# A change to a kernel

A Trainium2 kernel in Tile. Each change is traced through the code before it is run; then its result is given, and at the end why.

## The inputs

From the reference program:

~~~python
D_MODEL = 1024
BATCH = 1
SEQ = 256
DEPTH = 2
HEAD_DIM = 64
ROPE_THETA = 10000.0
Q_BLOCK = 128
LN_EPS = 1e-5
NSA_HEADS = 8
NSA_KV_HEADS = 2
NSA_GROUP = NSA_HEADS // NSA_KV_HEADS
CMP_BLOCK = 32
CMP_STRIDE = 16
CMP_HIDDEN = 2 * HEAD_DIM
SLC_BLOCK = 64
SLC_TOPN = 16
WINDOW = 512
FORCE_BONUS = 1.0e4
MOBA_HEADS = 8
MOBA_BLOCK = 256
MOBA_TOPK = 3
MOBA_Q_BLOCK = 32
SB_HEADS = 16
N_GROUPS = 4
EXPERTS_PER_GROUP = 4
N_EXPERTS = N_GROUPS * EXPERTS_PER_GROUP
TOPK_IN_GROUP = 2
EXPERT_HIDDEN = 256
DEEPNORM_ALPHA = float((2 * DEPTH) ** 0.25)
DEEPNORM_BETA = float((8 * DEPTH) ** -0.25)
N_EVEN = (DEPTH + 1) // 2
N_ODD = DEPTH // 2
NSA_Q_W = NSA_HEADS * HEAD_DIM
NSA_KV_W = NSA_KV_HEADS * HEAD_DIM
NSA_GATE_W = 3 * NSA_HEADS
MOBA_W = MOBA_HEADS * HEAD_DIM
EVEN_WIDTHS = (NSA_Q_W, NSA_KV_W, NSA_KV_W, NSA_KV_W, NSA_KV_W, NSA_KV_W, NSA_KV_W,
               NSA_GATE_W, MOBA_W, MOBA_W, MOBA_W)
EVEN_IN_W = sum(EVEN_WIDTHS)
EVEN_OUT_W = NSA_Q_W + MOBA_W
~~~

The reference program's inputs, by name, type and shape:

~~~text
x: float32 [1, 256, 1024]
positions: int32 [1, 256]
ab_w_in: float32 [1, 1024, 2840]
ab_w_out: float32 [1, 1024, 1024]
nsa_cmp_pos_k: float32 [1, 32, 64]
nsa_cmp_pos_v: float32 [1, 32, 64]
nsa_cmp_w1_k: float32 [1, 2048, 128]
nsa_cmp_w2_k: float32 [1, 128, 64]
nsa_cmp_w1_v: float32 [1, 2048, 128]
nsa_cmp_w2_v: float32 [1, 128, 64]
sb_w_in: float32 [1, 1024, 3072]
sb_w_out: float32 [1, 1024, 1024]
ln_mix_g: float32 [2, 1024]
ln_mix_b: float32 [2, 1024]
ln_ffn_g: float32 [2, 1024]
ln_ffn_b: float32 [2, 1024]
moe_w_grp: float32 [2, 1024, 4]
moe_b_grp: float32 [2, 4]
moe_w_rt: float32 [2, 4, 1024, 4]
moe_b_rt: float32 [2, 4, 4]
moe_w_gate: float32 [2, 16, 1024, 256]
moe_w_up: float32 [2, 16, 1024, 256]
moe_w_down: float32 [2, 16, 256, 1024]
~~~

## The kernel

This version passes the check below. Parts that the changes do not touch are left out, as marked.

~~~python
from contextlib import ExitStack, contextmanager, nullcontext
import numpy as np
import concourse.bass as bass
import concourse.tile as tile
from concourse import mybir
from concourse.bass import ds
from concourse._compat import with_exitstack
F32 = mybir.dt.float32
F32R = mybir.dt.float32r
BF16 = mybir.dt.bfloat16
I32 = mybir.dt.int32
AF = mybir.ActivationFunctionType
OP = mybir.AluOpType
AX = mybir.AxisListType
S, D, NT, NCH = 256, 1024, 2, 8
# ... lines 16 to 28 left out
def trunk(ctx, tc, io):
    nc = tc.nc
    V, A, PE, G, SP = nc.vector, nc.scalar, nc.tensor, nc.gpsimd, nc.sync
# ... lines 32 to 34 left out
    wk = ctx.enter_context(tc.tile_pool(name="wk", bufs=1))
    sm = ctx.enter_context(tc.tile_pool(name="sm", bufs=2))
    pacc = ctx.enter_context(tc.tile_pool(name="pacc", bufs=4, space=PS))
    cur = {}
    last = {}
# ... lines 40 to 45 left out
    def acc():
        return pacc.tile([128, 512], F32, name="acc", tag="acc")
    def pmt():
        return cur["pm"].tile([128, 512], F32, name="pmt", tag="m", bufs=cur["mb"])
    def pst():
        return cur["pm"].tile([128, 512], F32, name="pst", tag="s", bufs=2)
    def xbuf(shape, dt, name):
        return wk.tile(shape, dt, name=name, tag="xbuf")
    def chunks(w):
        return w.rearrange("p (c n) -> p c n", c=NCH)
    def load_block(src, n=512, pieces=1):
        w = wtile("wb")[:, 0:NCH * n].rearrange("p (c n) -> p c n", c=NCH)
        k = NCH // pieces
# ... lines 59 to 67 left out
    wr = cst.tile([128, 2, NCH, 32], F32, name="wr")
    w2 = cst.tile([128, 2, HD], F32, name="w2")
    lnT = cst.tile([128, 2, NCH, 2], F32, name="lnT")
# ... lines 71 to 104 left out
    before = cst.tile([128, 4, 4], BF16, name="before")
    V.tensor_scalar(before, ij, 0.0, None, op0=OP.is_lt)
# ... lines 107 to 135 left out
        for cc in (c1, c2, c3):
            V.scalar_tensor_tensor(ang, kk, -cc, ang, op0=OP.mult, op1=OP.add)
        V.tensor_scalar(ang[:, :, 0:32], ang[:, :, 0:32], float(np.float32(np.pi / 2)), None, op0=OP.add)
        lim = 3.1415925
        V.tensor_scalar(ang, ang, lim, -lim, op0=OP.min, op1=OP.max)
        sc = sm.tile([128, NT, 64], F32, name="sincos", tag="kk", bufs=1)
        A.activation(sc, ang, AF.Sin)
        act_set("natural_log_exp_and_others")
        for r, f in ((0, 1.0), (1, HD ** -0.5)):
            for h in range(2):
                V.tensor_scalar(COS[:, r, :, h * 32:h * 32 + 32], sc[:, :, 0:32], f, None, op0=OP.mult)
                V.tensor_scalar(SIN[:, r, :, h * 32:h * 32 + 32], sc[:, :, 32:64], f if h else -f, None, op0=OP.mult)
    bsw = cst.tile([128, 2, 2, 20], F32, name="bsw")
    def router_consts():
        for l in range(2):
            p = pmt()
            for c in range(NCH):
                PE.matmul(p[0:2, 0:20], lnT[:, l, c], wr[:, l, c, 0:20], start=(c == 0), stop=(c == NCH - 1))
            rows = sm.tile([2, 20], F32, name="rrow")
            V.tensor_copy(rows, p[0:2, 0:20])
            for i in range(2):
                PE.matmul(p[:, 32 + 32 * i:52 + 32 * i], identf[0:2, i:i + 1].to_broadcast([2, 128]), rows, start=True, stop=True)
            V.tensor_tensor(bsw[:, l, 0], p[:, 32:52], bsw[:, l, 0], OP.add)
            V.tensor_copy(bsw[:, l, 1], p[:, 64:84])
            V.tensor_tensor(wr[:, l], wr[:, l], lnT[:, l, :, 1:2].to_broadcast([128, NCH, 32]), OP.mult)
    def split(dst_h, dst_l, src):
        A.activation(dst_h, src, AF.Copy)
        if len(src.shape) == 3 and src.shape[1] == 2:
            for i in range(2):
                V.tensor_tensor(dst_l[:, i], src[:, i], dst_h[:, i].bitcast(F32), OP.subtract)
        elif len(src.shape) == 2 and src.shape[1] > 512:
            for i in range(0, src.shape[1], 512):
                V.tensor_tensor(dst_l[:, i:i + 512], src[:, i:i + 512], dst_h[:, i:i + 512].bitcast(F32), OP.subtract)
        else:
            last["lo"] = V.tensor_tensor(dst_l, src, dst_h.bitcast(F32), OP.subtract).ins
    def split_w(pp, wv, cq, n, fine=False):
        wh = pp.tile([128, 2, 512], F32R, name="wh", tag="wh", bufs=3)
        wl = pp.tile([128, 2, 512], F32R, name="wl", tag="wl", bufs=3)
        if fine:
            for c in range(2):
                split(wh[:, c, 0:n], wl[:, c, 0:n], wv[:, 2 * cq + c])
        else:
            split(wh[:, :, 0:n], wl[:, :, 0:n], wv[:, 2 * cq:2 * cq + 2, :])
        return wh, wl
    def proj_nat(pp, wv, n, xh, xl, fine=False, between=None):
        a = [acc(), acc()]
        for cq in range(4):
            wh, wl = split_w(pp, wv, cq, n, fine and cq == 0)
            for t in range(NT):
                ts = slice(t * 128, t * 128 + 128)
                for c in range(2):
                    cc = 2 * cq + c
                    PE.matmul(a[t][:, :n], xh[:, cc, ts], wh[:, c, :n], start=(cc == 0), stop=False)
                    PE.matmul(a[t][:, :n], xl[:, cc, ts], wh[:, c, :n], start=False, stop=False)
                    PE.matmul(a[t][:, :n], xh[:, cc, ts], wl[:, c, :n], start=False, stop=(cc == NCH - 1))
            if between:
                between(cq)
        return a
    def room_ahead(name):
        return wp.tile([128, 4096], F32R, name=name, tag="w").rearrange("p (c n) -> p c n", c=NCH)
    def split_ahead_hi(w, wh, cqs):
# ... lines 197 to 219 stand in the diff
            wh, wl = split_w(pp, wv, cq, 512)
            for f in range(4):
                o = a[f // 2][:, (f % 2) * 256:(f % 2) * 256 + 256]
                fs = slice(f * 128, f * 128 + 128)
                for c in range(2):
                    cc = 2 * cq + c
                    PE.matmul(o, wh[:, c, fs], xh[:, cc], start=(cc == 0 and f % 2 == 0), stop=False, skip_group_check=True)
                    PE.matmul(o, wh[:, c, fs], xl[:, cc], start=False, stop=False, skip_group_check=True)
                    PE.matmul(o, wl[:, c, fs], xh[:, cc], start=False, stop=(cc == NCH - 1), skip_group_check=True)
            if between:
                between(cq)
        return a
    def proj_T_half(pp, wv, f2, xh, xl, between=None):
        a = acc()
        for k in range(2):
            wh, wl = (pp.tile([128, 2, 512], F32R, name=n, tag=n, bufs=3).rearrange("p a (b n) -> p (a b) n", b=2) for n in ("wh", "wl"))
            w = wv[:, 4 * k:4 * k + 4, f2 * 256:f2 * 256 + 256]
            A.activation(wh, w, AF.Copy)
            for i in range(0, 4, 2):
                V.tensor_tensor(wl[:, i:i + 2], w[:, i:i + 2], wh[:, i:i + 2].bitcast(F32), OP.subtract)
            for f in range(2):
                o = a[:, f * 256:f * 256 + 256]
                fs = slice(f * 128, f * 128 + 128)
                for c in range(4):
                    cc = 4 * k + c
                    PE.matmul(o, wh[:, c, fs], xh[:, cc], start=(cc == 0 and f == 0), stop=False, skip_group_check=True)
                    PE.matmul(o, wh[:, c, fs], xl[:, cc], start=False, stop=False, skip_group_check=True)
                    PE.matmul(o, wl[:, c, fs], xh[:, cc], start=False, stop=(cc == NCH - 1), skip_group_check=True)
            if between:
                between(k)
        return a
    def rope(dst, a, nh, t, isq):
        src = a.rearrange("p (h d) -> p h d", d=HD)
        cb = COS[:, isq, t, :]
        sb = SIN[:, isq, t, :]
        tmp = cur["pp"].tile([128, 8, HD], F32, name="ropetmp", tag="ropetmp", bufs=2)
        V.tensor_tensor(dst, src, cb.unsqueeze(1).to_broadcast([128, nh, HD]), OP.mult)
        V.tensor_tensor(tmp[:, :nh, 0:32], src[:, :, 32:64], sb[:, 0:32].unsqueeze(1).to_broadcast([128, nh, 32]), OP.mult)
        V.tensor_tensor(tmp[:, :nh, 32:64], src[:, :, 0:32], sb[:, 32:64].unsqueeze(1).to_broadcast([128, nh, 32]), OP.mult)
        V.tensor_tensor(dst, dst, tmp[:, :nh], OP.add)
    def transp4(srcs, dst, pool=None, dve=False):
        p = pool() if pool else pmt()
        for i, s_ in enumerate(srcs):
            last["T"] = PE.transpose(p[:, i * 128:i * 128 + 128], s_, identf).ins
        pv = p[:, :len(srcs) * 128].rearrange("p (n q) -> p n q", q=128)
        if isinstance(dst, tuple):
            split(dst[0], dst[1], pv)
        elif dve:
            last["C"] = V.tensor_copy(dst, pv).ins
        else:
            A.activation(dst, pv, AF.Copy)
    def keep_warm(n, src, pool):
        p = pool()
        for _ in range(n):
            PE.matmul(p[:, 0:256], identf, src.to_broadcast([128, 256]), start=True, stop=True)
    def load_ln(i, gb):
        for v, src in ((gb[:, 0], io["lng"]), (gb[:, 1], io["lnb"])):
            SP.dma_start(v, src[i:i + 1].to_broadcast([128, D]))
        return gb
    @contextmanager
    def after_ln():
        with tc.issue_after(last["A"]), tc.issue_after(last["V"]):
            yield
    def ln_sum(r, accs):
# ... lines 284 to 287 left out
        last["m"] = V.tensor_scalar(st[:, 2:3], st[:, 0:1], st[:, 1:2], -1.0 / D, op0=OP.add, op1=OP.mult).ins
        return st
    def ln_rstd(r, accs, st):
        nmu, ve, rs, nt = st[:, 2:3], st[:, 3:4], st[:, 4:5], st[:, 5:6]
        for h in range(2):
            last["S"] = A.activation(accs[h], r[:, h * 512:h * 512 + 512], AF.Square, bias=nmu, accum_out=st[:, 6 + h:7 + h]).ins
# ... lines 294 to 296 left out
        last["A"] = A.activation(rs, rs, AF.Exp, scale=-0.5).ins
        V.tensor_scalar(ve, ve, -0.5, None, op0=OP.mult)
        V.scalar_tensor_tensor(nt, ve, rs, rs, op0=OP.mult, op1=OP.mult)
        last["R"] = V.tensor_scalar(rs, nt, 1.5, rs, op0=OP.add, op1=OP.mult).ins
        return rs
    def ln_tile(t, r, accs, gb, u, done, warm=0, gap=None):
        gt, bt = gb[:, 0], gb[:, 1]
        with tc.issue_after(last["V"] if t else last["lo"]):
            st = ln_sum(r, accs)
        if warm:
            keep_warm(warm, st[:, 2:3], pmt)
        with (tc.issue_after(last["lo"]) if t else nullcontext()):
            last["u"] = V.scalar_tensor_tensor(u, r, st[:, 2:3], gt, op0=OP.add, op1=OP.mult).ins
        rs = ln_rstd(r, accs, st)
        if gap:
            gap()
        for h in range(2):
            hs = slice(h * 512, h * 512 + 512)
            last["V"] = V.scalar_tensor_tensor(r[:, hs], u[:, hs], rs, bt[:, hs], op0=OP.mult, op1=OP.add).ins
            done(h)
    def wo_split(wo, xo, c):
        wh, wl = xo[0][:, c % 4], xo[1][:, c % 4]
        split(wh, wl, wo[c // 4][:, c % 4])
        return wh, wl
    def out_proj(a, oc, w, t, first, last, hs_=range(2)):
        wh, wl = w
        ts = slice(t * 128, t * 128 + 128)
        for h in hs_:
            hs = slice(h * 512, h * 512 + 512)
            PE.matmul(a[t][h], oc[:, 0, ts], wh[:, hs], start=first, stop=False)
            PE.matmul(a[t][h], oc[:, 1, ts], wh[:, hs], start=False, stop=False)
            PE.matmul(a[t][h], oc[:, 0, ts], wl[:, hs], start=False, stop=last)
    def load_wo(src):
        ws = []
        for i in range(2):
            w = wtile("wo").rearrange("p (c n) -> p c n", c=4)
            SP.dma_start(w, src[i])
            ws.append(w)
        return ws
    def mk_xT_half(x, xT, t, g, pool=None, dve=False):
        cs_ = slice(4 * g, 4 * g + 4)
        ts = slice(t * 128, t * 128 + 128)
        if isinstance(xT, tuple):
            dst = xT[0][:, cs_, ts], xT[1][:, cs_, ts]
        elif isinstance(xT, list):
            dst = xT[g][:, :, ts]
        else:
            dst = xT[:, cs_, ts]
# ... lines 345 to 364 left out
    def ln_route(l, x, a, oT, wo, xo, rT, pool):
        ws = [wo_split(wo, xo, 4 + c) for c in range(4)]
        lg = sm.tile([128, NT, 20], F32, name="lg")
# ... lines 368 to 372 left out
        def logits(t):
            p = acc()
            for c in range(NCH):
# ... lines 376 to 383 left out
        def finish(t):
# ... lines 385 to 387 left out
            V.scalar_tensor_tensor(lg[:, t], q, rss[t], bsw[:, l, 0], op0=OP.mult, op1=OP.add)
# ... lines 389 to 401 left out
        with tc.issue_after(last["m"]):
            mk_xT(x, rT, 1, pool, 2)
            last["E"] = last["C"]
# ... lines 405 to 408 left out
        keep_warm(1, lg[:, 1, 0:1], pool)
        xhl = None
        if cur["sparse"]:
            xhl = xbuf([128, 2, NT, D], F32R, "xhl")
            A.activation(xhl[:, 0, 0], x[:, 0], AF.Copy)
            G.tensor_tensor(xhl[:, 1, 0], x[:, 0], xhl[:, 0, 0].bitcast(F32), OP.subtract)
        norm(1)
        return lg, xhl
    def ln_affine(x, gb):
        for t in range(NT):
            for i, op in enumerate((OP.mult, OP.add)):
                for h in range(2):
                    hs = slice(h * 512, h * 512 + 512)
                    V.tensor_tensor(x[:, t, hs], x[:, t, hs], gb[:, i, hs], op)
    def mixer0(x, after_proj):
        with psum_pool("pm0", 1) as pm, sb_pool("mix0") as wk0:
            cur["pm"] = pm
            cur["mb"] = 2
            return mixer0_(wk0, x, after_proj)
    def mixer0_(wk, x, after_proj):
        xr = wtile("xr")[:, 0:NCH * S].rearrange("p (c n) -> p c n", c=NCH)
        wv0 = wtile("wb").rearrange("p (c n) -> p c n", c=NCH)
        for k in (slice(0, 1), slice(1, 2), slice(2, 4), slice(4, 6), slice(6, 8)):
            SP.dma_start(xr[:, k], io["xT"][:, k])
            SP.dma_start(wv0[:, k], io["w0"][0][:, k])
        xhl = xbuf([128, 2, NCH, S], F32R, "xhl")
        xh, xl = xhl[:, 0], xhl[:, 1]
        for k in (slice(0, 1), slice(1, 2), slice(2, 4), slice(4, 6), slice(6, 8)):
            split(xh[:, k], xl[:, k], xr[:, k])
        rk = wk.tile([128, NT, 6, HD], F32, name="rk", tag="rk")
        vcn = wk.tile([128, NT, 128], F32, name="vcn", tag="vcn")
        kv = wk.tile([128, 4, S], F32, name="kv", tag="kmT")
# ... lines 441 to 443 left out
        qaT = wk.tile([128, 4, S], F32, name="qaT", tag="qaT")
        oT = {}
        def put_oT(c, o):
            oT[c] = wk.tile([128, 2, S], F32R, name="oT", tag="oT", bufs=6)
# ... lines 448 to 450 left out
        wv = load_block(io["w0"][1], pieces=2)
# ... lines 452 to 455 left out
        def softmax_T(scp, t, nb, PT, ptb, gate):
# ... lines 457 to 459 left out
            P = wk.tile([128, 2, S], F32, name="Pm", tag="Pm", bufs=3)
# ... lines 461 to 464 left out
            if gate is not None:
# ... lines 466 to 527 left out
        a = proj_nat(pp, wv0, 512, xh, xl, True)
# ... lines 529 to 533 left out
        wvq = load_block(io["w0"][2])
        a = proj_nat(pp, wv1, 280, xh, xl)
# ... lines 536 to 543 left out
        a = proj_nat(pp, wv, 512, xh, xl)
# ... lines 545 to 554 left out
        for kv, (src, off) in enumerate(((rk, None), (vcn, None))):
            Dt = wk.tile([128, 2, S], F32, name="Dt", tag="Dt")
# ... lines 557 to 613 left out
        for c in range(4):
            r = slice(32 * c, 32 * c + 32)
            A.activation(vcr[r, c], p[r, 0:128].rearrange("p (g d) -> p g d", g=2), AF.Copy)
        pcT = wk.tile([128, 2, S], F32, name="pcT", tag="pcT")
        scs = pmt()
        for t in range(NT):
            for p_ in range(4):
                o = (t * 4 + p_) * 32
                PE.matmul(scs[:, o:o + 32], qaT[:, p_, t * 128:t * 128 + 128], kcT.rearrange("p g n -> p (g n)"), start=True, stop=True)
        pc = wk.tile([128, 2, NT, 4, 32], F32, name="pc", tag="Dt")
        V.memset(pc, 0.0)
        s2 = sm.tile([128, 2, NT, 4, NCMP], F32, name="cs2", bufs=1)
        for hf in range(2):
            for t in range(NT):
                V.tensor_tensor(s2[:, hf, t], scs[:, t * 128:t * 128 + 128].rearrange("p (h f n) -> p h f n", f=2, n=16)[:, :, hf, 0:NCMP],
                                cmneg[:, t].unsqueeze(1).to_broadcast([128, 4, NCMP]), OP.add)
        m2 = sm.tile([128, 2, NT, 4], F32, name="cm2", bufs=1)
        V.tensor_reduce(m2, s2, AX.X, OP.max)
        s2f = s2.rearrange("p a t h n -> p (a t h) n")
        m2f = m2.rearrange("p a t h -> p (a t h)")
        V.tensor_tensor(s2f, s2f, m2f.unsqueeze(2).to_broadcast([128, 16, NCMP]), OP.subtract)
        A.activation(s2, s2, AF.Exp)
        for hf in range(2):
            V.tensor_tensor(s2[:, hf], s2[:, hf], cmok.unsqueeze(2).to_broadcast([128, NT, 4, NCMP]), OP.mult)
        V.tensor_reduce(m2, s2, AX.X, OP.add)
        V.tensor_scalar(m2, m2, 1e-30, None, op0=OP.max)
        V.reciprocal(m2, m2)
        for hf in range(2):
            V.tensor_tensor(m2[:, hf], m2[:, hf], g3[:, :, 4 * hf:4 * hf + 4, 0], OP.mult)
        for hf in range(2):
            for t in range(NT):
                V.tensor_tensor(pc[:, hf, t, :, 0:NCMP], s2[:, hf, t], m2[:, hf, t].unsqueeze(2).to_broadcast([128, 4, NCMP]), OP.mult)
        for hf in range(2):
            transp4([pc[:, hf, t].rearrange("p h n -> p (h n)") for t in range(NT)],
                    pcT[:, hf].rearrange("p (t q) -> p t q", t=NT))
        wvk = load_block(io["w0"][3])
        nsa_pair(0)
        nsa_at = {(0,2):[1],(1,0):[2],(1,2):[3]}
        for b, wv in enumerate((wvq, wvk)):
            a = proj_nat(pp, wv, 512, xh, xl, between=lambda i: [nsa_pair(p_) for p_ in nsa_at.get((b, i), ())])
            if b == 0:
                wvv = load_block(io["w0"][4])
                dT = qmT = wk.tile([128, 4, S], F32, name="qmT", tag="qmT")
            else:
                dT = kmT = wk.tile([128, 4, S], F32, name="kmT", tag="kmT")
            for t in range(NT):
                rq = pp.tile([128, 8, HD], F32, name="rq", tag="rq", bufs=2)
                rope(rq, a[t], 8, t, 1 - b)
                transp4([rq[:, 2 * i:2 * i + 2].rearrange("p h d -> p (h d)") for i in range(4)], dT[:, :, t * 128:t * 128 + 128])
        a = proj_nat(pp, wvv, 512, xh, xl)
        vm = wk.tile([128, NT, 512], F32, name="vm", tag="qaT")
        for t in range(NT):
            V.tensor_copy(vm[:, t], a[t])
        pctx.__exit__(None, None, None)
        wo = load_wo(io["wo0"])
        xol = wp.tile([128, 4096], F32R, name="xol", tag="w").rearrange("p (c n) -> p c n", c=4)
        after_proj(0)
        xo = (xbuf([128, 4, D], F32R, "xo"), xol)
        a = [[acc(), acc()] for _ in range(NT)]
        for c in range(4):
            moba_pair(c)
            w = wo_split(wo, xo, c)
            for t in range(NT):
                out_proj(a, oT[c], w, t, c == 0, False)
# ... lines 678 to 688 stand in the diff
            split(oT[c][:, 0], oT[c][:, 1], o)
        def pair(c, qT, kT, vt):
            z2 = pm.tile([128, 2, 512], F32, name="z2", tag="z2")
            for ks, qs, o in ((slice(0, 128), slice(0, 256), 0), (slice(128, 256), slice(128, 256), 256)):
                for hf in range(2):
                    r = slice(64 * hf, 64 * hf + 64)
                    PE.matmul(z2[:, hf, o:o + qs.stop - qs.start], kT[r, c, ks], qT[r, c, qs], start=(o == 0), stop=False, skip_group_check=True)
            for hf in range(2):
                z = z2[:, hf]
                zd = z.rearrange("p (a n) -> p a n", a=2)[:, :, 0:128]
                PE.matmul(zd, identb, msq.unsqueeze(1).to_broadcast([128, 2, 128]), start=False, stop=True, skip_group_check=True)
            zz = z2[:, :, 0:384]
            e = wk.tile([128, 2, 384], F32, name="sbe", tag="sb", bufs=5)
            A.activation(e, zz, AF.Abs)
            A.activation(e, e, AF.Exp, scale=-1.0)
            A.activation(e, e, AF.Ln, bias=1.0)
            sp = e
            V.scalar_tensor_tensor(sp, zz, 0.0, e, op0=OP.max, op1=OP.add)
            sph = wk.tile([128, 2, 384], F32R, name="sph", tag="sb", bufs=5)
            spl = wk.tile([128, 2, 384], F32R, name="spl", tag="sb", bufs=5)
            split(sph, spl, sp)
            for hf in range(2):
                z = z2[:, hf]
                for s_ in (sph, spl):
                    PE.matmul(z[:, 0:384], ntri, s_[:, hf], start=False, stop=False, skip_group_check=True)
                    PE.matmul(z[:, 128:256], none_, s_[:, hf, 256:384], start=False, stop=(s_ is spl), skip_group_check=True)
            w = wk.tile([128, 2, 384], F32, name="sbw", tag="sb", bufs=5)
            A.activation(w, zz, AF.Exp)
            o = z2[:, 0]
            for k in range(2):
                for hf in range(2):
                    h = 2 * c + hf
                    PE.matmul(o[64 * hf:64 * hf + 64, 128 * k:256], vt[:, k, h * 64:h * 64 + 64],
                              w[:, hf, 256 * k:256 + 128 * k], start=(k == 0), stop=(k == 1))
            return o
        pctx = sb_pool("proj1", "right")
        pp = pctx.__enter__()
        def head_tiles():
            return [wk.tile([128, 4, S], F32, name=n, tag=n, bufs=2) for n in ("qT", "kT")] + [wk.tile([128, NT, 512], F32, name="vt", tag="vt", bufs=2)]
        def put_V(vt, a):
            for t in range(NT):
                V.tensor_copy(vt[:, t], a[t])
        def put_T(dT, a, s_, f2):
            V.tensor_scalar(dT[:, 2 * f2:2 * f2 + 2], a.rearrange("p (f n) -> p f n", f=2), s_, None, op0=OP.mult)
        def do_pair(c):
# ... lines 734 to 740 stand in the diff
                a = proj_T(pp, wv, xh, xl)
            for f2 in range(2):
                put_T(dT, a[f2], s_, f2)
        hv1 = head_tiles()
        wv = [load_block(io["w1s"][b]) for b in (5, 1, 3)]
        rest = [6, 7]
        plan = {(0,0):[0],(0,1):[1],(0,3):[2],(2,1):[3]}
        between = lambda c0: lambda i: [do_pair(c) for c in plan.get((c0, i), ())]
        put_V(hv1[2], proj_nat(pp, wv[0], 512, xh, xl, between=between(0)))
        a = proj_T(pp, wv[1], xh, xl, between=between(2))
        for f2 in range(2):
            put_T(hv1[0], a[f2], HD ** -0.5, f2)
        put_T(hv1[1], proj_T_half(pp, wv[2], 0, xh, xl), 1.0, 0)
        put_T(hv1[1], proj_T_half(pp, wv[2], 1, xh, xl, lambda i: do_pair(4 + i)), 1.0, 1)
        pctx.__exit__(None, None, None)
        wo = load_wo(io["wo1"])
        xol = wp.tile([128, 4096], F32R, name="xol", tag="w").rearrange("p (c n) -> p c n", c=4)
        after_proj(0)
        xo = (xbuf([128, 4, D], F32R, "xo"), xol)
        a = [[acc(), acc()] for _ in range(NT)]
        for c in range(4):
            if rest:
                do_pair(rest.pop(0))
            w = wo_split(wo, xo, c)
            for t in range(NT):
                out_proj(a, oT[c], w, t, c == 0, False)
        after_proj(1)
        rT = [wk.tile([128, 4, S], F32, name="rT", tag="qT", bufs=2) for _ in range(2)]
        return ln_route(1, x, a, oT, wo, xo, rT, lambda: pm.tile([128, 2, 512], F32, name="z2", tag="z2")[:, 0])
    def router(lg):
        G8 = NT * 4
        l4 = lg.rearrange("p t (g e) -> p t g e", e=4)
        lgr, le = l4[:, :, 0], l4[:, :, 1:5]
        def s8(name):
            return sm.tile([128, G8], F32, name=name)
        def s84(name):
            return sm.tile([128, G8, 4], F32, name=name, bufs=1)
        def b4(v):
            return v.unsqueeze(2).to_broadcast([128, G8, 4])
        n4 = G8 + NT
        lf = lg.rearrange("p t (g e) -> p (t g) e", e=4)
        li = lf.unsqueeze(3).to_broadcast([128, n4, 4, 4])
        lj = lf.unsqueeze(2).to_broadcast([128, n4, 4, 4])
        def s444(name):
            return sm.tile([128, n4, 4, 4], BF16, name=name, bufs=1)
        def by_t(v):
            return v.rearrange("p (t g) e -> p t g e", t=NT)
        ge, gt = s444("rge"), s444("rgt")
        V.tensor_tensor(ge, lj, li, OP.is_ge)
        V.tensor_tensor(gt, lj, li, OP.is_gt)
        V.tensor_tensor(ge, ge, before.unsqueeze(1).to_broadcast([128, n4, 4, 4]), OP.mult)
        V.tensor_tensor(gt, gt, behind.unsqueeze(1).to_broadcast([128, n4, 4, 4]), OP.mult)
        V.tensor_tensor(ge, ge, gt, OP.add)
        rank = sm.tile([128, NT, 5, 4], F32, name="rank4")
        V.tensor_reduce(rank.rearrange("p t g e -> p (t g) e"), ge, AX.X, OP.add)
        keep_warm(1, rank[:, 0, 0, 0:1], pmt)
        og = sm.tile([128, NT, 4], F32, name="og")
        V.tensor_scalar(og, rank[:, :, 0], 0.5, None, op0=OP.is_lt)
        ogf = og.rearrange("p t g -> p (t g)")
        Am = sm.tile([128, NT, NE], BF16, name="Am")
        last["Am"] = V.scalar_tensor_tensor(Am.rearrange("p t (g e) -> p t g e", e=4), rank[:, :, 1:5], 1.5, by_t(b4(ogf)),
# ... lines 802 to 804 left out
        with tc.issue_after(last["Am"]):
# ... lines 806 to 817 left out
        def weights():
# ... lines 819 to 824 left out
            for t in range(NT):
                ts = slice(4 * t, 4 * t + 4)
                V.scalar_tensor_tensor(w1_[:, ts], r1[:, ts], wg[:, t:t + 1], ogf[:, ts], op0=OP.mult, op1=OP.mult)
# ... lines 828 to 839 left out
    def moe(l, x, lg, xhl, out_tile, before_end=None):
        with psum_pool(f"pmo{l}", 4) as pm, sb_pool(f"moe{l}") as wk:
            cur["pm"] = pm
            cur["mb"] = 4
            moe_(pm, wk, l, x, lg, xhl, out_tile, before_end)
    def moe_(pm, wk, l, x, lg, xhl, out_tile, before_end):
# ... lines 846 to 850 left out
        weights, Am = router(lg)
        load_gu(l, 1)
        wloads[l, 2, 0] = {}
        for i in range(2):
            w = chunks(wtile("wgu"))
            SP.dma_start(w, io["wgu"][l * NE + 4 + i])
            for c in range(NCH):
# ... lines 858 to 862 left out
        xh, xl = xhl[:, 0], xhl[:, 1]
# ... lines 864 to 881 left out
        A.activation(xh[:, 1], x[:, 1], AF.Copy)
        for h, ins in enumerate((last["Am"], onehot(0, R[:, :, 0:4], CAP))):
            hs = slice(h * 512, h * 512 + 512)
            with tc.issue_after(ins):
                V.tensor_tensor(xl[:, 1, hs], x[:, 1, hs], xh[:, 1, hs].bitcast(F32), OP.subtract)
# ... lines 887 to 913 left out
        def rest_of_prep():
            Cw = weights()
            V.tensor_copy(C17[:, :, 0:NS], Cw[:, :, 0:NS])
            put_C(slice(0, NS))
# ... lines 918 to 955 left out
            put_C(slice(NS, NE + 1))
# ... lines 957 to 973 left out
        def load_gu_of(u, j):
            n = len(POS[u])
            k = NCH // n
# ... lines 977 to 981 left out
        def load_gu_one(u, i):
            w = chunks(wtile("wgu"))
            SP.dma_start(w, io["wgu"][l * NE:(l + 1) * NE][ds(expert(POS[u][i]), 1)].rearrange("e p c n -> p (e c) n"))
            for c in range(NCH):
# ... lines 986 to 989 left out
        def gather(u):
            w = 256 + (OCAP if u + 2 == OV else 0)
            g = wk.tile([128, NCH, 256 + OCAP], F32, name="xg", tag="xg")
            for c in range(NCH):
                p = pmt()
                for i, (t, src) in enumerate(((0, xh), (1, xh), (0, xl), (1, xl))):
# ... lines 996 to 1003 left out
        ST = wk.tile([128, NBK, S], F32R, name="ST", tag="ST")
        def mk_ST(q0, q1):
            for q in range(q0, q1, 2):
                p = pm.tile([128, 512], F32R, name="pmr", tag="m")
# ... lines 1008 to 1012 left out
        oacc = [[acc(), acc()] for _ in range(NT)]
        def lanes(u):
            n = len(POS[u])
            return [(k, slice(128 // n * k, 128 // n * (k + 1))) for k in range(n)]
        def gate_up(u, g):
            ws = wloads[l, u, 0]
            pg = pmt()
            for c in range(NCH):
                for k, r in lanes(u):
                    PE.matmul(pg[r, :], g[:, c, BASE[u] + r.start:BASE[u] + r.stop], ws[k, c],
                              start=(c == 0), stop=(c == NCH - 1), tile_position=(0, r.start))
# ... lines 1024 to 1038 left out
        def split_y(y, dst=None):
            yh, yl = dst or [wk.tile([128, 512], F32R, name=n, tag=n, bufs=2) for n in ("yh", "yl")]
            split(yh, yl, y)
            last["y"] = last["lo"]
            return yh, yl
        def down(u, dst=(None, None)):
            ys, hT, wd = [], hs[u], wloads[l, u, 1]
            for h in range(2):
# ... lines 1047 to 1051 left out
                ys.append(split_y(y, dst[h]))
            return ys
        def scatter(u, ys, ts=range(NT)):
            for t in ts:
# ... lines 1056 to 1062 left out
        def over_gate_up(gx):
            pg = pmt()
            for c in range(NCH):
                for k in range(4):
                    r = OCAP * k
                    PE.matmul(pg[r:r + OCAP, 0:128], gx[:, c, 256:256 + OCAP], wloads[l, OV, 0][0, c][:, k * 128:k * 128 + 128],
                              start=(c == 0), stop=(c == NCH - 1), tile_position=(0, r))
# ... lines 1070 to 1094 left out
        def over_scatter(yo, ts=range(NT)):
            for t in ts:
                for h in range(2):
                    r = slice(64 * h, 64 * h + 64)
# ... lines 1099 to 1109 left out
            ys[u] = over_down(hs[u]) if u == OV else down(u)
        def do_scatter(u, ts=range(NT)):
            (over_scatter(ys[u], ts) if u == OV else scatter(u, ys[u], ts))
        xg = gather(0)
        pg = front(0)
        sort()
        load_gu_of(3, 0)
        rest_of_prep()
        hid[0], ins = act_h(0, pg)
        with tc.issue_after(ins):
            ln_affine(x, gbm)
        pg = front(1)
        load_gu_of(3, 1)
        load_gu_one(OV, 0)
        hid[1], _ = act_h(1, pg)
        do_tr(0)
        mk_ST(0, 2)
        do_down(0)
        load_d_at(2, 1, wd_tile())
        load_d_of(3, 0, wd_tile())
        load_gu_of(5, 0)
        xg = gather(2)
        pg = front(2)
        load_gu_of(5, 1)
        load_gu_of(5, 2)
        hid[2], _ = act_h(2, pg)
        do_tr(1)
        mk_ST(2, 4)
        do_scatter(0)
        do_down(1)
        load_d_of(3, 1, wd_tile())
        load_d_of(OV, 0, wd_tile())
        pg = front(3)
        load_gu_of(5, 3)
        load_gu_of(6, 0)
        hid[3], _ = act_h(3, pg)
        do_tr(2)
        do_scatter(1)
        do_down(2)
        load_d_of(5, 0, wd_extra())
        load_d_of(5, 1, wd_tile())
        front(4)
        load_gu_of(6, 1)
        do_tr(3)
        mk_ST(4, NBK)
        do_scatter(2)
        do_down(3)
        load_d_of(5, 2, wd_tile())
        load_d_of(5, 3, wd_tile())
        xg = gather(5)
        pg = front(5)
        for j in range(2, 4):
            load_gu_of(6, j)
        w2 = wtile("wd").rearrange("p (e f n) -> p e f n", e=2, f=2)
        load_d_of(6, 0, w2[:, 0])
        load_d_of(6, 1, w2[:, 1])
        hid[5], _ = act_h(5, pg)
        do_tr(4)
        do_scatter(3)
        do_down(4)
        load_d_of(6, 2, wd_tile())
        do_tr(5)
        do_scatter(4)
        do_down(5)
        load_d_of(6, 3, wd_extra())
        gb = load_ln(2 * l + 1, wk.tile([128, 2, D], F32, name="lngb", tag="Poh"))
        pg = front(6)
        hid[6], _ = act_h(6, pg)
        do_tr(6)
        act_set("natural_log_exp_and_others")
        do_scatter(5, [0])
        yb = xbuf([128, 2, 2, 512], F32R, "yb")
        ys[6] = down(6, [(yb[:, h, 0], yb[:, h, 1]) for h in range(2)])
        if before_end:
            before_end(0)
        last["lo"] = last["y"]
        scatter_end(5, 6)
        lnu = wk.tile([128, NT, D], F32, name="lnu", tag="xg")
        for t in range(NT):
            out_tile(t, oacc[t], gb, lnu[:, t])
            if before_end:
                before_end(t + 1)
    def moe_dense(l, x, lg, xhl, out_tile, before_end=None):
        with psum_pool(f"pmd{l}", 4) as pm, sb_pool(f"moed{l}") as wk:
            cur["pm"] = pm
            cur["mb"] = 4
            moe_dense_(wk, l, x, lg, out_tile, before_end)
    def moe_dense_(wk, l, x, lg, out_tile, before_end):
        def rows(i):
            return load_ln(i, wk.tile([128, 2, D], F32, name="lngb", tag="lngb", bufs=2))
        ln_affine(x, rows(2 * l))
        gb = rows(2 * l + 1)
        weights, Am = router(lg)
        Cw = weights()
        xT = xbuf([128, NCH, S], F32, "xT")
        for t in range(NT):
            mk_xT(x, xT, t)
        oacc = [[acc(), acc()] for _ in range(NT)]
        for e in range(NE):
            w = chunks(wtile("wgu"))
            SP.dma_start(w, io["wgu"][l * NE + e])
            wd = wtile("wd")[:, 0:2048].rearrange("p (f n) -> p f n", f=2)
            SP.dma_start(wd, io["wd"][l * NE + e].rearrange("p (f n) -> p f n", f=2))
            for t in range(NT):
                pg = pmt()
                for c in range(NCH):
                    PE.matmul(pg, xT[:, c, t * 128:t * 128 + 128], w[:, c, :], start=(c == 0), stop=(c == NCH - 1))
                s_ = wk.tile([128, EH], F32, name="silu", tag="silu", bufs=2)
                A.activation(s_, pg[:, 0:EH], AF.Silu)
                h = wk.tile([128, EH], F32, name="hh", tag="hh", bufs=2)
                V.scalar_tensor_tensor(h, pg[:, EH:2 * EH], Cw[:, t, e:e + 1], s_, op0=OP.mult, op1=OP.mult)
                hT = wk.tile([128, 2, 128], F32, name="hT", tag="hT", bufs=2)
                transp4([h[:, i * 128:i * 128 + 128] for i in range(2)], hT)
                for hh in range(2):
                    for fc in range(2):
                        PE.matmul(oacc[t][hh], hT[:, fc], wd[:, fc, hh * 512:hh * 512 + 512],
                                  start=(e == 0 and fc == 0), stop=(e == NE - 1 and fc == 1))
        if before_end:
            before_end(0)
        last["lo"] = last["C"]
        for t in range(NT):
            out_tile(t, oacc[t], gb, wk.tile([128, D], F32, name="lnu", tag="xg", bufs=2))
            if before_end:
                before_end(t + 1)
    def program(sparse):
        moe_fn = moe if sparse else moe_dense
        cur["sparse"] = sparse
        x = wk.tile([128, NT, D], F32, name="xn", tag="xn")
        wctx = []
        def open_wx(l, part):
            if not sparse:
                return
            if part:
                load_gu(l, 0, [1])
                return
            c = sb_pool(f"wx{l}", "right")
            cur["wx"] = c.__enter__()
            wctx.append(c)
            load_gu(l, 0, [0])
            load_d(l, 0)
            load_d(l, 1)
        def close_wx():
            if wctx:
                wctx.pop().__exit__(None, None, None)
        lg, xhl = mixer0(x, lambda i: open_wx(0, i))
        box = []
        def mid(t, a, gb, u):
            if not box:
                xhl = xbuf([128, 2, NCH, S], F32R, "xhl")
                box.append((xhl[:, 0], xhl[:, 1]))
            def done(h):
                with (tc.issue_after(last["Q"]) if wbox and t == 0 else nullcontext()):
# ... lines 1262 to 1268 stand in the diff
                wbox.append(load_block(io["w1s"][4]))
# ... lines 1270 to 1283 stand in the diff
                return
            sts = []
            for k in range(NT):
                with tc.issue_after(last["lo"]):
                    sts.append(ln_sum(x[:, k], box1[k][0]))
            for k in range(NT):
                with tc.issue_after(last["m"]):
                    V.scalar_tensor_tensor(box1[k][1], x[:, k], sts[k][:, 2:3], gb[:, 0], op0=OP.add, op1=OP.mult)
            rs = [ln_rstd(x[:, k], box1[k][0], sts[k]) for k in range(NT)]
            for k in range(NT):
                for h in range(2):
                    hs = slice(h * 512, h * 512 + 512)
                    V.scalar_tensor_tensor(x[:, k, hs], box1[k][1][:, hs], rs[k], gb[:, 1, hs], op0=OP.mult, op1=OP.add)
                    SP.dma_start(io["out"][k * 128:k * 128 + 128, hs], x[:, k, hs])
        box1 = []
        moe_fn(1, x, lg, xhl, fin)
        close_wx()
    program(True)
    fmax = sm.tile([1, 1], F32, name="fmax")
    V.tensor_tensor(fmax, flag[:, 0:1], flag[:, 1:2], OP.max)
    fi = sm.tile([1, 1], I32, name="fi")
    V.tensor_copy(fi, fmax)
    r = nc.values_load(fi[0:1, 0:1], min_val=0, max_val=1)
    with tc.If(r > 0):
        program(False)
def _layout(i):
    c = np.ascontiguousarray
    f = {k: np.asarray(v) for k, v in i.items()}
    o = {}
    x = f["x"][0]
    o["x"] = c(x.reshape(2, 128, D).transpose(1, 0, 2))
    o["xT"] = c(x.T.reshape(8, 128, S).transpose(1, 0, 2))
    o["pos"] = c(f["positions"][0].reshape(2, 128).T)
    half = HD // 2
    inv = (10000.0 ** (-np.arange(half) / half)).astype(np.float32)
    o["invf"] = c(np.broadcast_to(inv, (128, half)))
    w = f["ab_w_in"][0]
    sp = np.cumsum([0, 512, 128, 128, 128, 128, 128, 128, 24, 512, 512, 512])
    qa, kc, vc, ksl, vsl, kw, vw, ga, qm, km, vm = [w[:, sp[j]:sp[j + 1]] for j in range(11)]
    def blk(a):
        return a.reshape(8, 128, a.shape[1]).transpose(1, 0, 2)
    perm = np.concatenate([np.r_[h * 64:h * 64 + 64, (h + 4) * 64:(h + 4) * 64 + 64] for h in range(4)])
    o["w0"] = c(np.stack([blk(np.concatenate([kc, ksl, kw, vc], 1)), blk(qa[:, perm]), blk(qm), blk(km), blk(vm)]))
    o["w0g"] = c(blk(np.concatenate([vsl, vw, ga], 1)))
    wo = f["ab_w_out"][0]
    wo = np.concatenate([wo[:512][perm], wo[512:]], 0)
    o["wo0"] = c(wo.reshape(2, 4, 128, D).transpose(0, 2, 1, 3))
    w1 = [f[k][0].reshape(16, 128, 128).transpose(1, 0, 2) for k in ("nsa_cmp_w1_k", "nsa_cmp_w1_v")]
    o["w1"] = c(np.concatenate(w1, 1))
    o["w2"] = c(np.stack([f["nsa_cmp_w2_k"][0], f["nsa_cmp_w2_v"][0]], 1))
    ps = [f[k][0].reshape(16, 2, 64).transpose(1, 2, 0).reshape(128, 16) for k in ("nsa_cmp_pos_k", "nsa_cmp_pos_v")]
    o["sml"] = c(np.concatenate(ps, 1))
    ws = f["sb_w_in"][0]
    o["w1s"] = c(np.stack([blk(ws[:, j * 512:j * 512 + 512]) for j in range(6)]))
    wo = f["sb_w_out"][0]
    o["wo1"] = c(wo.reshape(2, 4, 128, D).transpose(0, 2, 1, 3))
    o["lng"] = c(np.stack([f["ln_mix_g"][0], f["ln_ffn_g"][0], f["ln_mix_g"][1], f["ln_ffn_g"][1]]))
    o["lnb"] = c(np.stack([f["ln_mix_b"][0], f["ln_ffn_b"][0], f["ln_mix_b"][1], f["ln_ffn_b"][1]]))
    wr = np.concatenate([f["moe_w_grp"], f["moe_w_rt"].transpose(0, 2, 1, 3).reshape(2, D, 16), np.zeros((2, D, 12), np.float32)], 2)
    o["lnT"] = c(np.stack([f["ln_mix_b"], f["ln_mix_g"]], 2).reshape(2, 8, 128, 2).transpose(2, 0, 1, 3))
    o["wr"] = c(wr.reshape(2, 8, 128, 32).transpose(2, 0, 1, 3))
    o["br"] = c(np.concatenate([f["moe_b_grp"], f["moe_b_rt"].reshape(2, 16)], 1))
# ... lines 1346 to 1349 left out
def build(nc, arrays):
# ... lines 1351 to 1354 left out
    io["out"] = nc.dram_tensor("out", (S, D), F32, kind="ExternalOutput").ap()
    with _tile.TileContext(nc) as tc:
        trunk(tc, io)
def kernel(**inputs):
# ... lines 1359 to 1364 left out
    return r.results[0]["out"].reshape(1, S, D)
~~~

## The check

Each version is built for the chip and then run in the instruction-level simulator with its race detector on. The run must end, and the outputs must be finite and agree with the reference within bounds. A version can fail by a data race, a semaphore race, a deadlock, NaN or inf, wrong values, a read of memory that it has not written, or a refusal by the build. The simulator fills memory that was never written with NaN and refuses most reads of bytes that still belong to an earlier tile. Tile gives a tile its slot at its first write; tiles of one tag take their slots in the order in which the code first writes them, while other ready work may be reordered; a deadlock over slots is found when the kernel is built. The race detector takes semaphore waits and drains, with what follows from them, as order. Queue order serves between TensorE's matmuls and transposes, except in the row-tile case below; on another engine it does not order a compute instruction's write after an earlier compute instruction's read, whatever the distance. It also counts as data races, when nothing orders them, two engines on one PSUM bank and 32-partition quadrant, reads included; two matmuls from different row tiles of one tiling mode into one bank and quadrant; and two Pool instructions in which different Q7 cores both read or both write the same 16 partitions, the cores being counted from each operand's start partition. A wait on an engine's compute instruction covers its earlier compute instructions. Most reads of SBUF or PSUM bytes last written under another tensor's name are refused, padding included.

## Change 1, to the kernel above

~~~diff
--- before.py
+++ after.py
@@ -197,23 +197,18 @@
         for cq in cqs:
             k = slice(2 * cq, 2 * cq + 2)
             last["Q"] = A.activation(wh[:, k], w[:, k], AF.Copy).ins
-    def split_ahead_lo(w, wh, wl):
-        for c in range(NCH):
+    def split_ahead_lo(w, wh, wl, cs_):
+        for c in cs_:
             if c < 6:
                 G.tensor_tensor(wl[:, c], w[:, c], wh[:, c].bitcast(F32), OP.subtract)
             else:
                 with tc.issue_after(last["lo"]):
                     V.tensor_tensor(wl[:, c], w[:, c], wh[:, c].bitcast(F32), OP.subtract)
-    def proj_ahead(wh, wl, xh, xl):
-        a = [acc(), acc()]
-        for w_ in range(2):
-            for t in range(NT):
-                ts = slice(t * 128, t * 128 + 128)
-                for xx in ((xh, xl) if w_ == 0 else (xh,)):
-                    for c in range(NCH):
-                        PE.matmul(a[t], xx[:, c, ts], (wl if w_ else wh)[:, c], start=(w_ == 0 and xx is xh and c == 0),
-                                  stop=(w_ == 1 and c == NCH - 1))
-        return a
+    def proj_ahead(a, wh, wl, xh, xl, t, w_, cs_=range(NCH)):
+        ts = slice(t * 128, t * 128 + 128)
+        for xx in ((xh,) if w_ else (xh, xl)):
+            for c in cs_:
+                PE.matmul(a, xx[:, c, ts], (wl if w_ else wh)[:, c], start=(w_ == 0 and xx is xh and c == 0), stop=(w_ == 1 and c == NCH - 1))
     def proj_T(pp, wv, xh, xl, between=None):
         a = [acc(), acc()]
         for cq in range(4):
@@ -678,11 +673,11 @@
         after_proj(1)
         rT = [wk.tile([128, 4, S], F32, name="rT", tag=n) for n in ("qmT", "kmT")]
         return ln_route(0, x, a, oT, wo, xo, rT, pmt)
-    def mixer1(x, xh, xl, w0, after_proj):
+    def mixer1(x, xh, xl, va, after_proj):
         with psum_pool("pm1", 2) as pm, sb_pool("mix1") as wk1:
             cur["pm"] = pm
-            return mixer1_(pm, wk1, x, xh, xl, w0, after_proj)
-    def mixer1_(pm, wk, x, xh, xl, w0, after_proj):
+            return mixer1_(pm, wk1, x, xh, xl, va, after_proj)
+    def mixer1_(pm, wk, x, xh, xl, va, after_proj):
         oT = {}
         def put_oT(c, o):
             oT[c] = wk.tile([128, 2, S], F32R, name="oT", tag="oT", bufs=6)
@@ -734,7 +729,7 @@
             o = pair(c % 4, *(hv1 if c > 3 else hv0))
             put_oT(c, o[:, 0:256])
         hv0 = head_tiles()
-        put_V(hv0[2], proj_ahead(*w0, xh, xl))
+        put_V(hv0[2], va)
         for dT, blk, s_ in ((hv0[0], 0, HD ** -0.5), (hv0[1], 2, 1.0)):
             wv = load_block(io["w1s"][blk])
             with (after_ln() if blk == 0 else nullcontext()):
@@ -1262,7 +1257,7 @@
                     mk_xT_half(x, box[0], t, h)
             def gap():
                 with tc.issue_after(last["S"] if t else last["A"]):
-                    split_ahead_hi(*wbox, range(2 * t, 2 * t + 2))
+                    split_ahead_hi(*wbox[0:2], range(2 * t, 2 * t + 2))
             ln_tile(t, x[:, t], a, gb, u, done, 0 if t else 4, gap)
         def ahead(i):
             if i == 0:
@@ -1270,14 +1265,23 @@
                 wbox.append(room_ahead("wbh"))
             elif i == 1:
                 last["V0"] = last["V"]
-            else:
                 wbox.append(room_ahead("wbl"))
                 with tc.issue_after(last["V0"]):
-                    split_ahead_lo(*wbox)
-        wbox = []
+                    split_ahead_lo(*wbox, range(0, 3))
+                va.append(acc())
+                proj_ahead(va[0], *wbox[1:], *box[0], 0, 0)
+                proj_ahead(va[0], *wbox[1:], *box[0], 0, 1, range(0, 3))
+            else:
+                with tc.issue_after(last["V0"]):
+                    split_ahead_lo(*wbox, range(3, NCH))
+                va.append(acc())
+                proj_ahead(va[1], *wbox[1:], *box[0], 1, 0)
+                proj_ahead(va[0], *wbox[1:], *box[0], 0, 1, range(3, NCH))
+                proj_ahead(va[1], *wbox[1:], *box[0], 1, 1)
+        wbox, va = [], []
         moe_fn(0, x, lg, xhl, mid, ahead)
         close_wx()
-        lg, xhl = mixer1(x, *box[0], wbox[1:], lambda i: open_wx(1, i))
+        lg, xhl = mixer1(x, *box[0], va, lambda i: open_wx(1, i))
         def fin(t, a, gb, u):
             box1.append((a, u))
             if t == 0:
~~~

### Trace

1. The hunks, in order.
   - `split_ahead_lo` takes a chunk list `cs_`. It writes `wl[:, c]` on Pool for c < 6 and on VectorE for c = 6, 7.
   - `proj_ahead` no longer allocates. It takes one accumulator `a`, a row tile `t`, a pass selector `w_` and chunks `cs_` (default all 8).
   - `mixer1`/`mixer1_` take `va` in place of `w0`.
   - `put_V(hv0[2], va)` replaces the call that made the products.
   - `gap` passes `*wbox[0:2]` to `split_ahead_hi`.
   - `ahead(1)` now takes the `wbl` room, splits low chunks 0 to 2, takes one `acc` bank (tag "acc", 4 slots) and issues matmuls for t = 0.
   - `ahead(2)` splits chunks 3 to 7, takes a second `acc` bank and issues the remaining matmuls.
   - `va` is a new list, handed to `mixer1`.

2. Call order at the end of the MoE. `moe_` runs `before_end(0)`, `scatter_end(5, 6)`, then for t = 0 `out_tile(0, ...)` and `before_end(1)`, then for t = 1 `out_tile(1, ...)` and `before_end(2)`. `out_tile` is `mid`, which calls `ln_tile(t, ..., gap)`, and `before_end` is `ahead`. The traced order is therefore ahead(0), ln_tile(0) with gap(0), ahead(1), ln_tile(1) with gap(1), ahead(2). `moe_dense_` has the same order.

3. Arguments. After ahead(0), `wbox` is [block, wbh]. At gap(0), `wbox[0:2]` gives `w` and `wh`. In ahead(1), `wbl` is appended as the third entry, so at gap(1) the slice `[0:2]` still gives two operands and the call's arity holds. `split_ahead_lo(*wbox, range(0, 3))` passes w, wh, wl, cs_. `proj_ahead(va[0], *wbox[1:], *box[0], 0, 0)` passes a, wbh, wbl, xh, xl, t = 0, w_ = 0. All arities match.

4. PSUM slots. The four `oacc` banks fill tag "acc". `va[0]` is the fifth tile and must wait for a release. `oacc[0][0]` is last touched in `ln_rstd` of t = 0 by `A.activation(accs[h], r[...], AF.Square, ...)`, which is traced before ahead(1). A slot can be freed without anything that comes later. `va[1]` is the sixth tile, in ahead(2), and `oacc[0][1]` is free by the same line. No cycle shows here.

5. Accumulation flags. For `va[0]` with w_ = 0, `start` is true only for xx = xh and c = 0. The w_ = 1 call on range(0, 3) has neither start nor stop. The call on range(3, 8) sets stop at c = 7. Matmuls of `va[1]` come between them, and its start clears bits only in its own bank; the Trainium skill's PSUM page limits the clearing to the 2 KiB bank written. `va[0]` and `va[1]` are live together, so they are in different banks. The split group therefore adds up as intended.

6. Activations read in ahead(1). `proj_ahead(..., 0, 0)` reads `xh[:, c, 0:128]` and `xl[:, c, 0:128]` for c = 0..7. `done(h)` in ln_tile(0) calls `mk_xT_half(x, box[0], t, h)` for h = 0 and h = 1, each with chunks `4 * g` to `4 * g + 4` and columns `t * 128` onward. With t = 0 that covers all eight chunks of columns 0 to 127 before ahead(1). This read has its writers.

7. Low weights read in ahead(1). The w_ = 1 call reads `wl[:, 0..2]`. `split_ahead_lo(*wbox, range(0, 3))`, traced just before, writes `wl[:, 0..2]` from `w[:, c]` and `wh[:, c]` with c = 0, 1, 2. Those `wh` chunks come from gap(0) if its range reaches chunk 2; step 8 counts it.

8. High weights: which chunks exist at ahead(1)? The writer is `for cq in cqs: k = slice(2 * cq, 2 * cq + 2)` with `A.activation(wh[:, k], w[:, k], AF.Copy)`, called with `range(2 * t, 2 * t + 2)`.
   - gap(0): cq = 0, 1, so k = 0:2 and 2:4. Chunks 0 to 3 are written.
   - gap(1): cq = 2, 3, so k = 4:6 and 6:8. Chunks 4 to 7 are written.

   The low pass of step 7 is covered by chunks 0 to 2.

9. Is the whole of `wh` read before gap(1)? The call `proj_ahead(va[0], *wbox[1:], *box[0], 0, 0)` leaves `cs_=range(NCH)`. Its first trip is xx = xh with c = 0: `PE.matmul(a, xh[:, 0, 0:128], wbh[:, 0], start=True)`, which is written. c = 3 is the last written chunk. At c = 4 the moving operand is `wbh[:, 4]`, 512 fp32-sized columns at element 2048 of the tile, and no instruction traced so far has written it under that name. c = 5, 6, 7 follow, and the xl pass repeats them: 8 of the 16 matmuls read unwritten chunks.

10. Could gap(1) still run first? The copies into `wh[:, 4:8]` are traced in ln_tile(1), after ahead(1). Tile derives its edges from traced accesses, so these later writes become writes after the matmuls' reads and must wait for them. Reordering ready work cannot put the copies ahead. `tc.issue_after(last["S"])` only adds another predecessor to the copies. The early read is thus fixed on every schedule.

11. Could another line fill those chunks? `room_ahead` only calls `wp.tile([128, 4096], F32R, name=name, tag="w")` and reshapes it; it writes nothing. ahead(0) in the printed lines appends the block and the room. Before the change, `proj_ahead` ran inside mixer1, after both gaps, so all eight chunks were present. The bytes of `wbh[:, 4:8]` therefore hold whatever was in that "w" slot, an earlier tile's data or never-written memory. The tile already has its slot from gap(0), so the read is addressed to real bytes.

12. Remaining places.
   - ahead(2): `wh` is complete after gap(1), `wl[:, 3..7]` is written just before its use, and columns 128 to 255 of xh/xl come from `done` at t = 1. The reads there are covered.
   - `wbl` now takes its "w" slot one step earlier. Printed readers of the experts' streamed weights lie before ahead(1), though the bufs count of `wp` is on a left-out line.
   - `put_V` copies `va[0]` and `va[1]`, two [128, 512] banks, into `vt[:, t]`; shapes match.
   - Pool's operands are in SBUF, so the no-PSUM rule is not met.

13. Weighing. Slots, flags, arity and the low-part split close. The one fault is certain on every schedule: the t = 0 high pass in ahead(1) consumes `wbh[:, 4..7]`, which gap(1) writes only later. The first such matmul meets bytes that `wbh` has not written, and the check refuses stale bytes of another tile. If the slot had never been written, it would still be a read of unwritten memory. Wrong values would be the result only if such a read were allowed. The forecast is a read of unwritten or foreign memory.

Verdict before the run: it reads memory that it has not written, or goes out of bounds (chance of passing: 3 in 100).

### Result

The version read memory that it had not written, or went out of bounds.

~~~text
RuntimeError: Attempt to read data for sbuf tensor wbh_2714 (id: 405) accessed memory that's potentially conflicting with
  - wgu_2293 (line 45, id: 364)
~~~

## Trying a fix

Step 9 found this fault: `wbh_2714` (id 405) is the `wbh` room, whose chunks 4 to 7 are read before gap(1) writes them, and `wgu_2293` (id 364, line 45) is the earlier tile whose bytes remain there. Those high products must follow gap(1).

~~~diff
--- before.py
+++ after.py
@@ -1270,5 +1270,5 @@
                     split_ahead_lo(*wbox, range(0, 3))
                 va.append(acc())
-                proj_ahead(va[0], *wbox[1:], *box[0], 0, 0)
+                proj_ahead(va[0], *wbox[1:], *box[0], 0, 0, range(0, 4))
                 proj_ahead(va[0], *wbox[1:], *box[0], 0, 1, range(0, 3))
             else:
@@ -1277,4 +1277,5 @@
                 va.append(acc())
                 proj_ahead(va[1], *wbox[1:], *box[0], 1, 0)
+                proj_ahead(va[0], *wbox[1:], *box[0], 0, 0, range(4, NCH))
                 proj_ahead(va[0], *wbox[1:], *box[0], 0, 1, range(3, NCH))
                 proj_ahead(va[1], *wbox[1:], *box[0], 1, 1)
~~~

At `ahead(1)` the high pass now reads only chunks 0 to 3, which gap(0) wrote; chunks 4 to 7 are read at `ahead(2)`, after gap(1). `va[0]` still gets 24 matmuls, one start at c = 0 and its stop last, in its own bank. The remaining risk is the earlier slot of `wbl`, because the count of `wp` is not printed, and the longer life of `va[0]`. Two live banks of four should suffice, so a pass is likely. Chance of passing: 87 in 100.

The patched version passed the check.

The pass bears out the cause in the simulator; the patched version was not run on a chip. The patch cures the fault: each chunk of `wbh` is now read after the `gap` that writes it. It gives up part of the change, since 8 of the 19 matmuls placed in `ahead(1)` move to `ahead(2)`. The two hunks ran only together, so neither is proven alone. Another mend would let gap(0) write all eight chunks of `wbh`, which would leave the whole high pass in `ahead(1)`; it was not run.

## Why change 1 failed

The deciding rule, that most reads of bytes last written under another tile's name are refused, a matmul's operands here included, comes from the check and the message. Before the change, `proj_ahead` ran in `mixer1_`, after both calls of `gap`, so its full range had been written.

A chip would be harmed too: by the code's order, four of the eight chunks in that pass multiply old weights, so the values projection of the first 128 tokens would be wrong (not run).

The trace in hindsight. The forecast was right, and by the real cause. Steps 8 and 9 decided it, and step 10 rightly excluded reordering.

The result settles step 11's open choice: the bytes held an earlier tile's data, not never-written memory. Step 12 on the `wbl` slot rested on the left-out buffer count of `wp`, and said so; the patched version takes `wbl` at the same place and passes. No second fault showed.

To carry over. When a consumer is moved ahead of a later trip of a staged producer, list which chunks each trip writes and compare them with the range that the consumer reads at its new place. A later write in program order cannot supply an earlier read.
